# A change to a kernel

A Trainium2 kernel in raw Bass. Each change is traced through the code before it is run; then its result is given, and at the end why.

## The inputs

From the reference program:

~~~python
D_MODEL = 1024
BATCH = 1
SEQ = 256
DEPTH = 1
EPS = 1e-6
GDN_HEADS = 4
GDN_DK = 128
GDN_DV = 128
CONV_K = 4
CHUNK = 64
SWA_HEADS = 8
SWA_DH = 64
DILATED_BRANCHES = ((128, 1), (512, 4), (2048, 16))
SWA_BLOCK = 128
REL_BUCKETS = 32
REL_MAX_DIST = 2048
N_EXPERTS = 32
TOP_K = 4
D_FF = D_MODEL
SWIGLU_LIMIT = 7.0
SWIGLU_ALPHA = 1.702
MOE_BLOCK = 256
IN_WIDTHS = (GDN_HEADS * GDN_DK, GDN_HEADS * GDN_DK, GDN_HEADS * GDN_DV, GDN_HEADS * GDN_DV,
             GDN_HEADS, GDN_HEADS, SWA_HEADS * SWA_DH, SWA_HEADS * SWA_DH, SWA_HEADS * SWA_DH)
IN_DIM = sum(IN_WIDTHS)
CONV_DIM = 2 * GDN_HEADS * GDN_DK + GDN_HEADS * GDN_DV
MIX_WIDTH = GDN_HEADS * GDN_DV + SWA_HEADS * SWA_DH
kernel_name = 'hymba_gdn_dilated_swa_moe'
_drawn_inputs = setup_inputs
def setup_inputs(seed: int = 0) -> dict:
    key = jax.random.key(seed)
    ks = jax.random.split(key, 18)
    f32 = jnp.float32
    L = DEPTH
    nrm = jax.random.normal
    dt = jnp.exp(jax.random.uniform(ks[5], (L, GDN_HEADS), f32, math.log(1e-3), math.log(1e-1)))
    return {
        'x': nrm(ks[0], (BATCH, SEQ, D_MODEL), f32),
        'norm1_w': 1.0 + 0.05 * nrm(ks[1], (L, D_MODEL), f32),
        'w_in': nrm(ks[2], (L, D_MODEL, IN_DIM), f32) * D_MODEL ** -0.5,
        'conv_w': nrm(ks[3], (L, CONV_K, CONV_DIM), f32) * CONV_K ** -0.5,
        'a_log': jnp.log(jax.random.uniform(ks[4], (L, GDN_HEADS), f32, 1.0, 16.0)),
        'dt_bias': dt + jnp.log(-jnp.expm1(-dt)),
        'gdn_norm_w': 1.0 + 0.05 * nrm(ks[6], (L, GDN_DV), f32),
        'q_norm_w': 1.0 + 0.05 * nrm(ks[7], (L, SWA_DH), f32),
        'k_norm_w': 1.0 + 0.05 * nrm(ks[8], (L, SWA_DH), f32),
        'rel_bias': 0.5 * nrm(ks[9], (REL_BUCKETS, SWA_HEADS), f32),
        'w_out': nrm(ks[10], (L, MIX_WIDTH, D_MODEL), f32) * MIX_WIDTH ** -0.5,
        'norm2_w': 1.0 + 0.05 * nrm(ks[11], (L, D_MODEL), f32),
        'w_router': nrm(ks[12], (L, D_MODEL, N_EXPERTS), f32) * D_MODEL ** -0.5,
        'b_router': 0.01 * nrm(ks[13], (L, N_EXPERTS), f32),
        'w_gate_up': nrm(ks[14], (L, N_EXPERTS, D_MODEL, 2 * D_FF), f32) * D_MODEL ** -0.5,
        'b_gate_up': 0.01 * nrm(ks[15], (L, N_EXPERTS, 2 * D_FF), f32),
        'w_down': nrm(ks[16], (L, N_EXPERTS, D_FF, D_MODEL), f32) * D_FF ** -0.5,
        'b_down': 0.01 * nrm(ks[17], (L, N_EXPERTS, D_MODEL), f32),
    }
def setup_inputs(seed=0):
    import zlib
    import numpy as np
    out = dict(_drawn_inputs(seed))
    spreads = {}
    factors = {'k_norm_w': 4.171, 'b_gate_up': 8.0, 'b_down': 8.0}
    for name, (base, spread) in spreads.items():
        noise = np.random.default_rng([zlib.crc32(name.encode()), seed]).standard_normal(out[name].shape)
        drawn = base * np.exp(spread * noise) if base else spread * noise
        out[name] = __import__('jax').numpy.asarray(drawn.astype(out[name].dtype))
    for name, factor in factors.items():
        out[name] = (out[name] * factor).astype(out[name].dtype)
    return out
~~~

## The kernel

This version passes the check below. Parts that the changes do not touch are left out, as marked.

~~~python
import math
from contextlib import ExitStack
import concourse.bass as bass
import numpy as np
from concourse import mybir
ALU = mybir.AluOpType
ACT = mybir.ActivationFunctionType
AX_X = mybir.AxisListType.X
F32 = mybir.dt.float32
I32 = mybir.dt.int32
U32 = mybir.dt.uint32
P = 128
EPS = 1e-6
HG, DK = 4, 128
HS, DH = 8, 64
CONV_K = 4
BRANCHES = ((128, 1), (512, 4), (2048, 16))
# ... lines 18 to 24 stand in the diff
ABSENT = 1024.0
# ... lines 26 to 49 left out
PE_STAGES = {1, 2, 3, 4, 5, 6, 7, "K", 8, 9, 10, 11, 12, 13}
DVE_STAGES = PE_STAGES | {"M", "N"}
ACT_STAGES = {3, 4, 5, 7, 8, 9, "M", "N"}
# ... lines 53 to 63 left out
PE_DONE, DVE_DONE, ACT_DONE = (stage_counts(x) for x in (PE_STAGES, DVE_STAGES, ACT_STAGES))
# ... lines 65 to 69 left out
class Tally:
    def __init__(self, eng, sem):
        self.eng, self.sem, self.n = eng, sem, 0
    def mark(self, ins):
        ins.then_inc(self.sem, 1)
        self.n += 1
    def step(self, ins):
        self.mark(ins)
        self.eng.wait_ge(self.sem, self.n)
def hybrid_layer(nc, x, norm1_w, w_in, conv_w, a_log, dt_bias, gdn_norm_w, q_norm_w, k_norm_w,
                 rel_bias, w_out, norm2_w, w_router, b_router, w_gate_up, b_gate_up, w_down,
                 b_down, dist_table, out):
    S, D = x.shape[1], x.shape[2]
    T = S // P
    KT = D // P
# ... lines 85 to 87 left out
    MAXB = N_EXP + (S * TOP_K - N_EXP) // SLOTS + 1
# ... lines 89 to 91 left out
    with ExitStack() as ctx:
        def sb(name, shape, dt=F32):
            return ctx.enter_context(nc.sbuf_tensor(name, shape, dt))
        def sem(name):
# ... lines 96 to 105 stand in the diff
        zswa = store[:, 4 * SLOT + ZPAD:4 * SLOT + ZPAD + ZSWA].rearrange("p (u n) -> p u n", n=512)
# ... lines 107 to 115 stand in the diff
        ones = sb("ones", [P, P])
        ucum = sb("ucum", [P, P])
        ustr = sb("ustr", [P, P])
# ... lines 119 to 125 stand in the diff
        wba = gate[:, 0, S:S + KT * N_EXP].rearrange("p (k n) -> p k n", k=KT)
        brt = sb("brt", [P, N_EXP])
# ... lines 128 to 130 left out
        nrows = sb("nrows", [2 * KT, P])
        w12 = sb("w12", [P, 2 * KT])
        w2p = sb("w2p", [P, KT])
        nrm = sb("nrm", [P, 8, 32])
        rel = sb("rel", [REL_BUCKETS + 1, HS])
# ... lines 136 to 146 stand in the diff
        MAT = [dict(N=mats[:, 3 * t + 0], L=mats[:, 3 * t + 1], A=mats[:, 3 * t + 2],
                    D=zpm[:, 3 * t + 0], E=zpm[:, 3 * t + 1], F=zpm[:, 3 * t + 2],
                    G=a1m[:, 2 * t], H=a1m[:, 2 * t + 1], I=zswa[:, t], V=zswa[:, 2 + t])
               for t in range(T)]
        cw_rows = mats[0:CONV_K * 12, 5, 0:P]
# ... lines 152 to 168 stand in the diff
        SG = qk[:, 2, 0:T * 2 * SLOTS].rearrange("p (t s) -> p t s", t=T)
# ... lines 170 to 176 stand in the diff
        ex = [r3[:, 192 + 32 * t:224 + 32 * t] for t in range(T)]
# ... lines 178 to 186 stand in the diff
        fd_dram = nc.dram_tensor("bias_by_distance", [HS, P, TW], F32, kind="Internal").ap()
        ld_x = [sem(f"ld_x{t}") for t in range(T)]
        ld_nrows, ld_w2p, ld_ba, ld_small, ld_rel = (
            sem(n) for n in ("ld_nrows", "ld_w2p", "ld_ba", "ld_small", "ld_rel"))
        ld_win = [sem(f"ld_win{i}") for i in range(4)]
        ld_wout, ld_wr, ld_moe = sem("ld_wout"), sem("ld_wr"), sem("ld_moe")
        ld_tile = [sem(f"ld_tile{i}") for i in range(6)]
        st_dist, ld_bias, st_out = sem("st_dist"), sem("ld_bias"), sem("st_out")
        consts, rel_one = sem("consts"), sem("rel_one")
        dve_step, act_step, pool_step = sem("dve_step"), sem("act_step"), sem("pool_step")
        w12_psum, w12_ready, wr_ready = sem("w12_psum"), sem("w12_ready"), sem("wr_ready")
# ... lines 198 to 208 left out
        gdn_psum, gdn_dve, gdn_act = sem("gdn_psum"), sem("gdn_dve"), sem("gdn_act")
        s_psum, s_max, p_exp, p_ready, pt_psum, pt_ready, o_psum, o_ready = (
            sem(n) for n in ("s_psum", "s_max", "p_exp", "p_ready", "pt_psum", "pt_ready", "o_psum", "o_ready"))
        h_psum, h_ready, h_sq, h_rstd, hn_ready, hT_psum, hT_left, hT_right = (
            sem(n) for n in ("h_psum", "h_ready", "h_sq", "h_rstd", "hn_ready", "hT_psum", "hT_left", "hT_right"))
        lg_psum, lg_max, lg_exp, mask_ready, gates_ready, gT_psum, gT_ready = (
            sem(n) for n in ("lg_psum", "lg_max", "lg_exp", "mask_ready", "gates_ready", "gT_psum", "gT_ready"))
        cnt_psum, nb_ready, end_psum, rank_psum, rt_psum, rt_ready, tab_psum, tab_ready = (
            sem(n) for n in ("cnt_psum", "nb_ready", "end_psum", "rank_psum", "rt_psum", "rt_ready", "tab_psum",
                             "tab_ready"))
        w_used = sem("w_used")
# ... lines 220 to 227 stand in the diff
            sem(n) for n in ("xg_psum", "xg_ready", "xgT_psum", "xgT_ready", "y_ready", "acc_done",
                             "out_ready"))
        block = ctx.enter_context(nc.Block())
        win = w_in[0].rearrange("(k p) n -> p k n", p=P)
# ... lines 232 to 244 stand in the diff
            at = slot_at(2 * (j % 4))
            return store[:, at:at + 2 * SLOT].rearrange("p (k n) -> p k n", n=512)
        def heads(ap, h=HG):
            return ap.rearrange("p (h n) -> p h n", h=h)
        def wide(cols, n):
            return cols.unsqueeze(2).to_broadcast([cols.shape[0], cols.shape[1], n])
        def each_head(mask):
            return mask.unsqueeze(1).to_broadcast([P, HG, P])
        def expert_tile(e_ap, tile):
            if tile < 4:
                half, m = divmod(tile, 2)
                src = w_gate_up[0][e_ap, half * 4 * P:(half + 1) * 4 * P, :]
                return src.rearrange("a (p m i) n -> p m (a i n)", p=P, m=2)[:, m]
            half = tile - 4
            src = w_down[0][e_ap, half * 4 * P:(half + 1) * 4 * P, :]
            return src.rearrange("a (p c) n -> p (a c n)", p=P)
        def tile_dst(tile, odd=0):
            return store[:, bass.ds(slot_at(2 * tile, odd), 2 * SLOT)]
# ... lines 263 to 270 stand in the diff
                if j >= 4:
                    sp.wait_ge(z_psum, 2 * (j - 4) + 3)
                sp.dma_start(piece(j), win[:, :, c0:c0 + 512]).then_inc(ld_win[j % 4], 16)
                if j == 3:
                    sp.wait_ge(dist_ready, 1)
                    sp.dma_start(fd_dram, fdist.unsqueeze(1).to_broadcast([HS, P, TW])).then_inc(st_dist, 16)
# ... lines 277 to 280 left out
                    sp.dma_start(wout, w_out[0].rearrange("(k p) n -> p k n", p=P)).then_inc(ld_wout, 16)
# ... lines 282 to 334 stand in the diff
                sp.dma_start(out[0, t * P:(t + 1) * P, c], hx[:, t, c]).then_inc(st_out, 16)
            sp.wait_ge(st_out, 16 * 2 * T)
        @block.gpsimd
        def _(pool):
# ... lines 339 to 347 left out
            c.mark(pool.affine_select(ident[:], ident[:], [[-1, P]], ALU.not_equal, 1.0, base=0,
                                      channel_multiplier=1))
            c.mark(pool.memset(zpad[:, :, 0:CONV_K - 1], 0.0))
            c.mark(pool.affine_select(ucum[:], ones[:], [[1, P]], ALU.is_ge, 0.0, base=0,
                                      channel_multiplier=-1))
# ... lines 353 to 360 stand in the diff
            c.mark(pool.iota(col[:, 8:9], [[0, 1]], base=0, channel_multiplier=1,
                             allow_small_or_imprecise_dtypes=True))
            c.mark(pool.iota(parity[:].rearrange("p (h o) -> p h o", o=2), [[0, MAXB // 2], [1, 2]], base=0,
                             channel_multiplier=0))
# ... lines 365 to 377 left out
            for u in range(2 * T):
# ... lines 379 to 382 left out
                    pool.wait_ge(swa_ss, u - 1)
# ... lines 384 to 390 stand in the diff
            st = Tally(act, act_step)
            act.wait_ge(consts, 8)
            st.mark(act.activation(nrm[:, 0, 8:9], col[:, 2:3], ACT.Sqrt))
            xs = Tally(act, x_sq)
            for t in range(T):
                act.wait_ge(ld_x[t], 16)
# ... lines 397 to 489 left out
            gs, hs, hl, hnr, le, gtr = (Tally(act, q) for q in (gsilu, h_sq, hT_left, hn_ready, lg_exp, gT_ready))
            def square_half(t, hf):
                act.wait_ge(h_ready, 2 * t + hf + 1)
                c = slice(hf * 512, (hf + 1) * 512)
                st.step(act.activation(hn[:, t, c], hx[:, t, c], ACT.Square,
# ... lines 495 to 501 stand in the diff
                                       bias=col[:, 0:1], scale=1.0 / D))
                h_left(t)
                square_half(t, 1)
                hs.mark(act.activation(nrm[:, 1, t:t + 1], nrm[:, 0, 2 * t + 1:2 * t + 2], ACT.Sqrt,
                                       bias=nrm[:, 0, 4 + t:5 + t], scale=1.0 / D))
# ... lines 507 to 509 left out
            def exps(t):
                act.wait_ge(lg_max, t + 1)
# ... lines 512 to 518 stand in the diff
                if kind == "z":
# ... lines 520 to 551 left out
                elif kind == "T":
                    act.wait_ge(pt_psum, a + 1)
                    if a >= 2:
                        act.wait_ge(o_psum, a - 1)
# ... lines 556 to 563 left out
                    gates_turned(a)
# ... lines 565 to 573 stand in the diff
            with act.Fori(0, n_blocks) as b:
# ... lines 575 to 577 left out
                act.copy(SGT, bank[7][:, 0:S]).then_inc(SGT_ready, 1)
                act.wait_ge(xg_psum, b + 2)
                act.copy(xg, bank[6][:]).then_inc(xg_ready, 1)
                act.wait_ge(wdn_used, 2 * b + 2)
                act.copy(yb, bank[7][:]).then_inc(y_ready, 1)
        @block.vector
        def _(dve):
            st = Tally(dve, dve_step)
            Tally(dve, rel_one).mark(dve.memset(rel[REL_BUCKETS:REL_BUCKETS + 1, :], 1.0))
            dve.wait_ge(consts, 9)
            dg = Tally(dve, diag_ready)
            def rstd_diag(t):
# ... lines 590 to 597 stand in the diff
                dve.wait_ge(xT_psum, i + 1)
                xt.mark(dve.tensor_tensor(xnT[:, 4 * q:4 * q + 4, t * P:(t + 1) * P], heads(bank[i][:]),
# ... lines 600 to 608 stand in the diff
            dd = Tally(dve, dec_dve)
# ... lines 610 to 684 left out
            gr2, sr = Tally(dve, gates_ready), Tally(dve, S_ready)
            def h_add(t):
                for hf in range(2):
                    dve.wait_ge(h_psum, 2 * t + hf + 1)
                    v = hx[:, t, hf * 512:(hf + 1) * 512]
# ... lines 690 to 696 stand in the diff
                dve.wait_ge(lg_psum, t + 1)
# ... lines 698 to 706 left out
            def place(t):
                dve.wait_ge(rank_psum, t + 1)
# ... lines 709 to 711 left out
            def shares(t):
                dve.wait_ge(lg_exp, t + 1)
# ... lines 714 to 720 stand in the diff
                    if 8 <= a <= 10:
# ... lines 722 to 768 left out
                        st.step(dve.tensor_copy(m["D"], X[:]))
# ... lines 770 to 774 left out
                        st.step(dve.tensor_copy(m["D"], Y[:]))
# ... lines 776 to 781 left out
                        gdn.mark(dve.tensor_copy(m["D"], Y[:]))
                    elif s == "K":
                        st.step(dve.tensor_tensor(heads(m["I"]), heads(Y[:]), wide(gd[:, 10, t], P), ALU.mult))
# ... lines 785 to 792 left out
                            st.mark(dve.tensor_tensor(heads(m["I"]), heads(Y[:]), wide(gd[:, 8, t], P), ALU.mult))
# ... lines 794 to 799 left out
                            gdn.mark(dve.tensor_copy(m["D"], X[:]))
                        else:
                            st.step(dve.tensor_tensor(heads(m["F"]), heads(Y[:]), wide(gd[:, 7, t], P), ALU.mult))
                            gdn.mark(dve.tensor_tensor(m["D"], X[:], m["F"], ALU.add))
# ... lines 804 to 810 left out
                        st.step(dve.tensor_tensor(heads(m["D"]), heads(m["D"]), wide(nrm[:, 6, 4 * t:4 * t + 4], P),
                                                  ALU.mult))
                        gdn.mark(dve.tensor_tensor(m["D"], m["D"], gate[:, t], ALU.mult))
# ... lines 814 to 859 left out
            st.step(dve.tensor_scalar(more, cnt, float(SLOTS), None, ALU.is_gt))
            for j in range(2, S // SLOTS):
# ... lines 862 to 873 stand in the diff
            st.step(dve.tensor_scalar(oh, iota_b[:], beg, None, ALU.is_ge))
            st.step(dve.scalar_tensor_tensor(out=oh, in0=iota_b[:], scalar=end, in1=oh, op0=ALU.is_lt,
# ... lines 876 to 884 left out
            dve.wait_ge(nbl_psum, 1)
            tr.mark(dve.tensor_copy(nbl[0:1, 0:MAXB], bank[1][0:1, 128:128 + MAXB]))
            shares(1)
            dve.wait_ge(tab_psum, 1)
# ... lines 889 to 895 stand in the diff
                for t in range(T):
                    ins = dve.tensor_scalar(SEL[:, t, :], slot2[:, 0, :], RM[:, t, bass.ds(b + 1, 1)], None,
                                            ALU.is_equal)
                ins.then_inc(S_ready, 1)
# ... lines 900 to 909 left out
                dve.scalar_tensor_tensor(out=up, in0=up, scalar=1.0, in1=gt, op0=ALU.add,
                                         op1=ALU.mult).then_inc(dve_step, 1)
# ... lines 912 to 915 left out
                dve.tensor_tensor(gt.rearrange("q (c r) -> q r c", c=4), up.rearrange("q (r c) -> q r c", c=4),
# ... lines 917 to 926 stand in the diff
                v = hx[:, t, hf * 512:(hf + 1) * 512]
                dve.tensor_tensor(v, bank[i][:], v, ALU.add).then_inc(out_ready, 1)
        @block.tensor
# ... lines 930 to 940 stand in the diff
                pe.wait_ge(diag_ready, t + 1)
                for k in range(4):
# ... lines 943 to 949 stand in the diff
                if i >= 3:
# ... lines 951 to 1040 left out
            def project(i, ks):
                t, hf = divmod(i, 2)
                for k in ks:
                    lhsT = mix_gdn[:, k] if k < HG else mix_swa[:, k - HG]
# ... lines 1045 to 1056 stand in the diff
                for k in range(4):
# ... lines 1058 to 1073 stand in the diff
                         skip_group_check=True)
# ... lines 1075 to 1077 left out
                if t:
# ... lines 1079 to 1088 stand in the diff
                    halved = ("y", a, None) in ORDER
# ... lines 1090 to 1095 left out
                    continue
# ... lines 1097 to 1109 stand in the diff
                    continue
# ... lines 1111 to 1243 left out
            pe.wait_ge(gdn_dve, DVE_DONE[1, 13])
# ... lines 1245 to 1267 stand in the diff
                last.then_inc(xgT_psum, 1)
            pe.wait_ge(nb_ready, 1)
# ... lines 1270 to 1278 stand in the diff
                        last = mm(bank[2 * t + hf][:], SGT[SLOTS * hf:SLOTS * (hf + 1), t * P:(t + 1) * P],
                                  yb[SLOTS * hf:SLOTS * (hf + 1), :], start=False, stop=False,
                                  skip_group_check=True)
                        if final:
                            last.then_inc(acc_done, 1)
# ... lines 1284 to 1308 stand in the diff
                    mm(dst[SLOTS * hf:SLOTS * (hf + 1), :], oh_cur[N_EXP * c:N_EXP * (c + 1), :],
                       bgu[N_EXP * c:N_EXP * (c + 1), :], start=True, stop=False)
# ... lines 1311 to 1318 stand in the diff
                                  store[:, slot_at(k, odd) + c0:slot_at(k, odd) + c0 + 512], start=False, stop=k == KT - 1)
                    if k % 2:
                        last.then_inc(wgu_used, 1)
                    if first and k == 0:
# ... lines 1323 to 1340 stand in the diff
                for f in range(KT):
                    if f % 4 == 0:
                        pe.wait_ge(ld_tile[4 + f // 4], 16 * (b + 1))
# ... lines 1344 to 1348 left out
                    if f % 4 == 3:
                        last.then_inc(wdn_used, 1)
            def expert_block(b, odd):
                gate_up(b, odd)
                pe.wait_ge(y_ready, b)
# ... lines 1354 to 1362 stand in the diff
            with pe.Fori(0, (two_less + 1) >> 1) as pair:
# ... lines 1364 to 1367 left out
            pe.wait_ge(y_ready, n_blocks)
# ... lines 1369 to 1388 left out
~~~

## The check

Each version is built for the chip and then run in the instruction-level simulator with its race detector on. The run must end, and the outputs must be finite and agree with the reference within bounds. A version can fail by a data race, a semaphore race, a deadlock, NaN or inf, wrong values, a read of memory that it has not written, or a refusal by the build. The simulator fills memory that was never written with NaN and refuses most reads of bytes that still belong to an earlier tile.

## Change 1, to the kernel above

~~~diff
--- before.py
+++ after.py
@@ -18,7 +18,7 @@
 REL_BUCKETS, REL_MAX_DIST = 32, 2048
 N_EXP, TOP_K = 32, 4
 LIMIT, ALPHA = 7.0, 1.702
-EARLY_BLOCKS = 8
+EARLY_BLOCKS = 6
 SLOTS = 64
 MASKED = -1e30
 FAR = 1e30
@@ -96,10 +96,11 @@
             return ctx.enter_context(nc.semaphore(name))
         SLOT = 2048
         ZPAD, ZSWA, MATS = 12 * (S + 4), 3 * T * 512, 6 * 512
-        store = sb("store", [P, 4 * SLOT + ZPAD + ZSWA + MATS + 10 * SLOT])
+        store = sb("store", [P, 4 * SLOT + ZPAD + ZSWA + MATS + 12 * SLOT])
         REST = 4 * SLOT + ZPAD + ZSWA + MATS
         END = REST + 8 * SLOT
-        assert ZPAD + ZSWA + MATS >= 4 * SLOT + 3 * S
+        SIDE = END + 2 * SLOT
+        assert ZPAD + ZSWA + MATS >= 4 * SLOT + 1024
         hx = sb("hx", [P, T, D])
         arena1 = sb("arena1", [P, T, D])
         arena2 = store[:, END:END + KT * S].rearrange("p (k s) -> p k s", k=KT)
@@ -107,9 +108,9 @@
         qkT = sb("qkT", [P, 2, HS // 2, S])
         zpad = store[:, 4 * SLOT:4 * SLOT + ZPAD].rearrange("p (c s) -> p c s", c=12)
         conv = sb("conv", [P, 12, S])
-        gate = sb("gate", [P, T, HG * DK])
-        bias = sb("bias", [P, HS, S])
-        sc = sb("sc", [P, 2, 512])
+        bias = store[:, SIDE:SIDE + SLOT].rearrange("p (h s) -> p h s", h=HS)
+        gate = store[:, SIDE + SLOT:SIDE + SLOT + D].rearrange("p (t n) -> p t n", t=T)
+        sc = store[:, SIDE + SLOT + D:SIDE + 2 * SLOT].rearrange("p (g n) -> p g n", g=2)
         pt = store[:, END + SLOT + D:END + 2 * SLOT].rearrange("p (g n) -> p g n", g=2)
         mats = store[:, REST - MATS:REST].rearrange("p (m n) -> p m n", n=512)
         ident = sb("ident", [P, P])
@@ -119,7 +120,6 @@
         m_in, m_out, m_tri = (gate[:, 1, P * i:P * (i + 1)] for i in range(3))
         slot2 = sb("slot2", [P, 2, SLOTS])
         rep4 = sb("rep4", [N_EXP, P])
-        iota_e = sb("iota_e", [P, N_EXP])
         iota_b = sb("iota_b", [N_EXP, MAXB])
         col = sb("col", [P, 64])
         gd = sb("gd", [P, 12, T, HG])
@@ -136,11 +136,12 @@
         parity = sb("parity", [1, MAXB], I32)
         nbl = sb("nbl", [1, 64], I32)
         hn = arena1
-        xnT, hnT = arena2, arena2
+        xnT = arena2
+        hnT = conv[:, 0:HG].rearrange("p c s -> p (c s)").rearrange("p (k n) -> p k n", n=P)
         diag = [sc[:, t, 0:P] for t in range(T)]
         junk = bias[:].rearrange("p h s -> p (h s)").rearrange("p (t d) -> p t d", t=T)
         baT, fold = gate[:, 0, 0:S], nrm[:, 7, 16:16 + 2 * HG]
-        mix_gdn, mix_swa = arena2[:, 0:HG], conv[:, 2 * HG:3 * HG]
+        mix_gdn, mix_swa = conv[:, HG:2 * HG], conv[:, 2 * HG:3 * HG]
         ug = arena1[:, 0, :].rearrange("p (t n) -> p t n", t=T)
         a1m = arena1[:].rearrange("p t d -> p (t d)").rearrange("p (m n) -> p m n", n=512)
         zpm = store[:, 4 * SLOT:4 * SLOT + 6 * 512].rearrange("p (m n) -> p m n", n=512)
@@ -152,17 +153,14 @@
         fdist = pt[0:HS, 0, 0:TW]
         dtab = pt[0:REL_BUCKETS + 1, 1, 0:TW]
         wout = store[:, REST + 4 * SLOT:REST + 8 * SLOT].rearrange("p (k n) -> p k n", n=D)
-        bgu = bias[:].rearrange("p h s -> p (h s)")[:, 0:512]
-        bdn = gate[0:N_EXP].rearrange("p t d -> p (t d)")
-        wr = sc[:, 0, 0:KT * N_EXP].rearrange("p (k e) -> p k e", e=N_EXP)
+        bgu = store[:, REST - 512:REST]
         cv = conv[:].rearrange("p c s -> p (c s)").rearrange("p (m n) -> p m n", n=512)
         xg, xgT, gt, up, sg, actT = (cv[:, m] for m in range(6))
         qk = qkT[:].rearrange("p a b s -> p (a b s)").rearrange("p (m n) -> p m n", n=512)
         yb = qk[:, 0]
+        wr = yb[:, 0:KT * N_EXP].rearrange("p (k e) -> p k e", e=N_EXP)
+        bdn = yb[:, KT * N_EXP:2 * KT * N_EXP]
         xg_rows = xg.rearrange("q (p i) -> q i p", i=4)
-        xgT_parts = xgT.rearrange("p (i h s) -> p h i s", i=4, h=2)
-        hn_rows = [[hn[:, t, h * 512:(h + 1) * 512].rearrange("q (p i) -> q i p", i=4) for h in range(2)]
-                   for t in range(T)]
         SGT = qk[:, 1, 0:S]
         SEL = qk[:, 1, S:S + T * SLOTS].rearrange("p (t s) -> p t s", t=T)
         oh_cur = qk[:, 1, S + T * SLOTS:S + T * SLOTS + SLOTS]
@@ -170,7 +168,7 @@
         RM = qk[:, 2, 256:256 + T * MAXB].rearrange("p (t b) -> p t b", t=T)
         GB = qk[:, 2, 256 + T * MAXB:256 + 2 * T * MAXB].rearrange("p (t b) -> p t b", t=T)
         r3 = qk[:, 3]
-        late = store[:, REST - 3 * S:REST]
+        tables = store[0:N_EXP, REST - 1024:REST - 512]
         top = [r3[:, 16 * t:16 * t + 8] for t in range(T)]
         lg = [r3[:, 32 + 40 * t:32 + 40 * t + N_EXP + 4] for t in range(T)]
         left = [r3[:, 112 + 40 * t:112 + 40 * t + N_EXP + 4] for t in range(T)]
@@ -178,9 +176,11 @@
         gone = [r3[:, 256 + 32 * t:288 + 32 * t] for t in range(T)]
         mask = [r3[:, 384 + 32 * t:416 + 32 * t] for t in range(T)]
         rm = [r3[:, 448 + 32 * t:480 + 32 * t] for t in range(T)]
-        gates = [qk[:, 2, 32 * t:32 * t + 32] for t in range(T)]
-        oh, ohr, since = (late[0:N_EXP, 64 * i:64 * i + MAXB] for i in range(3))
-        rmT, gT = late[0:N_EXP, S:2 * S], late[0:N_EXP, 2 * S:3 * S]
+        gates = [r3[:, 320 + 32 * t:352 + 32 * t] for t in range(T)]
+        gates4 = [qk[:, 2, P * t:P * (t + 1)] for t in range(T)]
+        oh, ohr, since = (tables[:, 64 * i:64 * i + MAXB] for i in range(3))
+        gT = [conv[:, HG + t, 0:P] for t in range(T)]
+        rmT = conv[0:N_EXP, HG + T:HG + 2 * T, 0:P]
         more, end, beg = (col[0:N_EXP, c:c + 1] for c in (24, 25, 26))
         bank = [ctx.enter_context(nc.psum_tensor(f"bank{i}", [P, 512], F32)) for i in range(8)]
         swa_s = [bank[5], bank[6]]
@@ -220,8 +220,7 @@
         wgu_used, wdn_used = sem("wgu_used"), sem("wdn_used")
         g_min, sig_ready, act_ready, actT_psum, actT_ready = (
             sem(n) for n in ("g_min", "sig_ready", "act_ready", "actT_psum", "actT_ready"))
-        xg0_psum, xg0_ready, nbl_psum, rmT_ready = (
-            sem(n) for n in ("xg0_psum", "xg0_ready", "nbl_psum", "rmT_ready"))
+        nbl_psum, rmT_ready = sem("nbl_psum"), sem("rmT_ready")
         S_ready, SG_ready, oh_ready, SGT_psum, SGT_ready = (
             sem(n) for n in ("S_ready", "SG_ready", "oh_ready", "SGT_psum", "SGT_ready"))
         xg_psum, xg_ready, xgT_psum, xgT_ready, y_ready, acc_done, out_ready = (
@@ -232,13 +231,12 @@
         PIECES = [512, 0, 1024, C_SWA, C_SWA + 512, C_SWA + 1024, C_GATE]
         CONV_AT = {1: 4, 2: 6, 3: 0, 4: 2, 5: 8, 6: 10}
         H_BANK = [0, 1, 5, 6]
-        XG0_BANK = [0, 6]
         L2_SQ = [sc[:, 0], sc[:, 1], a1m[:, 2], a1m[:, 3]]
         L2_BANK = [2, 3, 0, 1]
         def slot_at(slot, odd=0):
             if slot < 4:
                 return slot * SLOT + odd * 4 * SLOT
-            if slot < 6:
+            if slot < 8:
                 return REST + (slot - 4) * SLOT + odd * 8 * SLOT
             return REST + (slot - 4) * SLOT
         def piece(j):
@@ -263,8 +261,7 @@
         @block.sync
         def _(sp):
             sp.dma_start(hx[:, 0, :], x[0, 0:P, :]).then_inc(ld_x[0], 16)
-            sp.dma_start(nrows[0:KT, :], norm1_w.rearrange("a (k p) -> (a k) p", p=P)).then_inc(ld_nrows, 16)
-            sp.dma_start(nrows[KT:2 * KT, :], norm2_w.rearrange("a (k p) -> (a k) p", p=P)).then_inc(ld_nrows, 16)
+            sp.dma_start(hx[:, 1, :], x[0, P:2 * P, :]).then_inc(ld_x[1], 16)
             sp.dma_start(dtab, dist_table).then_inc(ld_rel, 16)
             sp.dma_start(cw_rows, conv_w[0].rearrange("i (c p) -> (i c) p", p=P)).then_inc(ld_rel, 16)
             for j, c0 in enumerate(PIECES):
@@ -282,53 +279,56 @@
             for i in (3, 0, 1, 2):
                 sp.wait_ge(z_psum, 2 * (3 if i == 3 else 4 + i) + 3)
                 sp.dma_start(tile_dst(i), expert_tile(slice(0, 1), i)).then_inc(ld_tile[i], 16)
-            sp.wait_ge(pt_psum, 5)
+            sp.wait_ge(s_psum, 6)
             sp.dma_start(wr, w_router[0].rearrange("(k p) e -> p k e", p=P)).then_inc(ld_wr, 16)
-            sp.wait_ge(s_max, 6)
+            for c in range(4):
+                sp.dma_start(bdn[N_EXP * c:N_EXP * (c + 1), :], b_down[0][:, c * S:(c + 1) * S]).then_inc(ld_moe, 16)
+            sp.wait_ge(o_psum, 6)
+            sp.dma_start(tile_dst(2, 1), expert_tile(slice(1, 2), 2)).then_inc(ld_tile[2], 16)
+            sp.wait_ge(gdn_dve, DVE_DONE[1, 12])
+            sp.dma_start(tile_dst(1, 1), expert_tile(slice(1, 2), 1)).then_inc(ld_tile[1], 16)
             for c in range(4):
                 sp.dma_start(bgu[N_EXP * c:N_EXP * (c + 1), :], b_gate_up[0][:, c * 512:(c + 1) * 512]
                              ).then_inc(ld_moe, 16)
-            sp.wait_ge(o_psum, 6)
-            sp.wait_ge(gdn_dve, DVE_DONE[1, 12])
-            sp.dma_start(tile_dst(1, 1), expert_tile(slice(1, 2), 1)).then_inc(ld_tile[1], 16)
+            sp.wait_ge(s_max, 6)
+            sp.wait_ge(pt_psum, 6)
             sp.wait_ge(gdn_dve, DVE_DONE[1, "N"])
-            sp.dma_start(bdn, b_down[0]).then_inc(ld_moe, 16)
+            sp.dma_start(tile_dst(3, 1), expert_tile(slice(1, 2), 3)).then_inc(ld_tile[3], 16)
+            sp.wait_ge(gdn_psum, PE_DONE[1, 13])
+            sp.dma_start(tile_dst(0, 1), expert_tile(slice(1, 2), 0)).then_inc(ld_tile[0], 16)
             sp.wait_ge(w_used, 1)
             sp.dma_start(tile_dst(5), expert_tile(slice(0, 1), 5)).then_inc(ld_tile[5], 16)
             sp.wait_ge(h_psum, 2 * T)
             sp.dma_start(tile_dst(4), expert_tile(slice(0, 1), 4)).then_inc(ld_tile[4], 16)
-            sp.dma_start(tile_dst(0, 1), expert_tile(slice(1, 2), 0)).then_inc(ld_tile[0], 16)
-            sp.wait_ge(lg_psum, T)
-            sp.dma_start(tile_dst(2, 1), expert_tile(slice(1, 2), 2)).then_inc(ld_tile[2], 16)
             sp.wait_ge(tab_ready, 3)
-            sp.wait_ge(consts, 21)
+            sp.wait_ge(consts, 20)
             n_blocks = sp.value_load(nbl[0:1, MAXB:MAXB + 1], min_val=N_EXP, max_val=NB_MAX)
             def expert_of(b):
                 return sp.value_load(nbl[0:1, bass.ds(b, 1)], min_val=0, max_val=N_EXP - 1)
-            def load_sets(m, lag):
-                e = expert_of(m + (2 - lag))
-                odd = sp.value_load(parity[0:1, bass.ds(m + (2 - lag), 1)], min_val=0, max_val=1)
-                loads = sp.snap(16 * m + (32 - 16 * lag))
-                for i in range(3):
-                    sp.wait_ge(wgu_used, 4 * m + (i + 1 - 4 * lag))
-                    sp.wait_ge(ld_tile[i], loads)
-                    sp.dma_start(tile_dst(i, odd), expert_tile(bass.ds(e, 1), i)).then_inc(ld_tile[i], 16)
-            def load_rest(m, lag):
-                e = expert_of(m + (1 - lag))
-                for i in range(3, 6):
-                    if i == 3:
-                        sp.wait_ge(wgu_used, 4 * m + (4 - 4 * lag))
-                    else:
-                        sp.wait_ge(wdn_used, 2 * m + (i - 3 - 2 * lag))
-                    sp.dma_start(tile_dst(i), expert_tile(bass.ds(e, 1), i)).then_inc(ld_tile[i], 16)
+            def load_block(m, ahead):
+                e_next, e = expert_of(m + 1), expert_of(m)
+                odd = sp.value_load(parity[0:1, bass.ds(m + 1, 1)], min_val=0, max_val=1)
+                for i in range(5):
+                    if i == ahead:
+                        for hf in range(2):
+                            sp.wait_ge(wdn_used, 2 * m + (hf - 1))
+                            sp.dma_start(tile_dst(4 + hf), expert_tile(bass.ds(e, 1), 4 + hf)
+                                         ).then_inc(ld_tile[4 + hf], 16)
+                    if i < 4:
+                        sp.wait_ge(wgu_used, 4 * m + (i - 3))
+                        sp.wait_ge(ld_tile[i], 16 * m + 16)
+                        sp.dma_start(tile_dst(i, odd), expert_tile(bass.ds(e_next, 1), i)).then_inc(ld_tile[i], 16)
             with sp.Fori(1, EARLY_BLOCKS + 1) as b:
-                load_sets(b, 1)
-                load_rest(b, 1)
-            with sp.Fori(EARLY_BLOCKS + 1, n_blocks - 1) as b:
-                load_rest(b, 1)
-                load_sets(b, 1)
+                load_block(b, 4)
+            for k in (3, 2, 1):
+                load_block(EARLY_BLOCKS + 4 - k, k)
+            with sp.Fori(EARLY_BLOCKS + 4, n_blocks - 1) as b:
+                load_block(b, 0)
             two_less = sp.value_load(nbl[0:1, MAXB + 1:MAXB + 2], min_val=N_EXP - 2, max_val=NB_MAX - 2)
-            load_rest(two_less, 0)
+            e_last = expert_of(two_less + 1)
+            for hf in range(2):
+                sp.wait_ge(wdn_used, 2 * two_less + (hf + 1))
+                sp.dma_start(tile_dst(4 + hf), expert_tile(bass.ds(e_last, 1), 4 + hf)).then_inc(ld_tile[4 + hf], 16)
             for i in range(2 * T):
                 t, c = i // 2, slice((i % 2) * 512, (i % 2 + 1) * 512)
                 sp.wait_ge(out_ready, i + 1)
@@ -353,8 +353,6 @@
             c.mark(pool.affine_select(ustr[:], ones[:], [[1, P]], ALU.is_gt, 0.0, base=0,
                                       channel_multiplier=-1))
             c.mark(pool.iota(slot2[:], [[0, 2], [1, SLOTS]], base=0, channel_multiplier=0,
-                             allow_small_or_imprecise_dtypes=True))
-            c.mark(pool.iota(iota_e[:], [[1, N_EXP]], base=0, channel_multiplier=0,
                              allow_small_or_imprecise_dtypes=True))
             c.mark(pool.iota(iota_b[:], [[1, MAXB]], base=0, channel_multiplier=0,
                              allow_small_or_imprecise_dtypes=True))
@@ -384,7 +382,8 @@
                 sq.mark(pool.tensor_tensor(sc[:, u % 2], zswa[:, u], zswa[:, u], ALU.mult))
         @block.scalar
         def _(act):
-            act.dma_start(hx[:, 1, :], x[0, P:2 * P, :]).then_inc(ld_x[1], 16)
+            act.dma_start(nrows[0:KT, :], norm1_w.rearrange("a (k p) -> (a k) p", p=P)).then_inc(ld_nrows, 16)
+            act.dma_start(nrows[KT:2 * KT, :], norm2_w.rearrange("a (k p) -> (a k) p", p=P)).then_inc(ld_nrows, 16)
             act.dma_start(rel[0:REL_BUCKETS, :], rel_bias).then_inc(ld_rel, 16)
             act.wait_ge(consts, 1)
             act.dma_start(wba[:, :, 0:2 * HG], win[:, :, C_BA:C_BA + 2 * HG]).then_inc(ld_ba, 16)
@@ -495,7 +494,9 @@
                                        accum_out=nrm[:, 0, 2 * t + hf:2 * t + hf + 1]))
             def h_left(t):
                 act.wait_ge(hT_psum, 2 * t + 1)
-                hl.mark(act.copy(hnT[:, 4:8, t * P:(t + 1) * P], heads(bank[2 * t][:])))
+                if t:
+                    act.wait_ge(lg_psum, t)
+                hl.mark(act.copy(hnT[:, 0:4], heads(bank[2 * t][:])))
             def h_sums(t):
                 square_half(t, 0)
                 st.step(act.activation(nrm[:, 0, 4 + t:5 + t], nrm[:, 0, 2 * t:2 * t + 1], ACT.Identity,
@@ -512,7 +513,7 @@
                 le.mark(act.activation(ex[t], lg[t][:, 0:N_EXP], ACT.Exp, bias=nrm[:, 7, t:t + 1]))
             def gates_turned(t):
                 act.wait_ge(gT_psum, t + 1)
-                gtr.mark(act.copy(gT[:, t * P:(t + 1) * P], bank[7][0:N_EXP, t * P:(t + 1) * P]))
+                gtr.mark(act.copy(gT[t], bank[7][:, t * P:(t + 1) * P]))
             def fetch_table(func):
                 st.step(act.activation(nrm[:, 0, 8:9], col[:, 2:3], func))
             for kind, a, s in ORDER:
@@ -565,9 +566,11 @@
             h_sums(1)
             h_normed(1)
             exps(1)
+            act.wait_ge(xg_psum, 1)
+            Tally(act, xg_ready).mark(act.copy(xg, bank[6][:]))
+            act.wait_ge(rt_psum, 1)
+            Tally(act, rmT_ready).mark(act.copy(rmT, bank[3][0:N_EXP, 0:S].rearrange("e (t n) -> e t n", t=T)))
             fetch_table(ACT.Sigmoid)
-            act.wait_ge(rt_psum, 1)
-            Tally(act, rmT_ready).mark(act.copy(rmT, bank[3][0:N_EXP, 0:S]))
             gates_turned(1)
             act.wait_ge(tab_ready, 6)
             n_blocks = act.value_load(nbl[0:1, MAXB:MAXB + 1], min_val=N_EXP, max_val=NB_MAX)
@@ -590,8 +593,6 @@
                 dve.wait_ge(x_sq, t + 1)
                 st.step(dve.reciprocal(nrm[:, 1, 2 + t:3 + t], nrm[:, 1, t:t + 1]))
                 dg.mark(dve.tensor_scalar(diag[t], ident[:], nrm[:, 1, 2 + t:3 + t], None, ALU.mult))
-            dve.wait_ge(w12_psum, 1)
-            Tally(dve, w12_ready).step(dve.tensor_copy(w12[:], bank[4][:, 0:2 * KT]))
             xt = Tally(dve, xnT_ready)
             def turned_x(i):
                 t, q = divmod(i, 2)
@@ -600,9 +601,11 @@
                                           wide(w12[:, 4 * q:4 * q + 4], P), ALU.mult))
             rstd_diag(0)
             rstd_diag(1)
+            dve.wait_ge(w12_psum, 1)
+            Tally(dve, w12_ready).step(dve.tensor_copy(w12[:], bank[4][:, 0:2 * KT]))
             for i in range(2 * T):
                 turned_x(i)
-            dve.wait_ge(consts, 21)
+            dve.wait_ge(consts, 20)
             st.mark(dve.tensor_scalar(own[:], iota_b[:], col[0:N_EXP, 8:9], None, ALU.is_equal))
             st.mark(dve.tensor_copy(rep4[:].rearrange("e (c f) -> e c f", c=4),
                                     ident[0:N_EXP, 0:N_EXP].unsqueeze(1).to_broadcast([N_EXP, 4, N_EXP])))
@@ -690,7 +693,7 @@
                     hr.mark(dve.tensor_tensor(v, bank[H_BANK[2 * t + hf]][:], v, ALU.add))
             def h_right(t):
                 dve.wait_ge(hT_psum, 2 * t + 2)
-                hrt.mark(dve.tensor_copy(hnT[:, 0:4, t * P:(t + 1) * P], heads(bank[2 * t + 1][:])))
+                hrt.mark(dve.tensor_copy(hnT[:, 4:8], heads(bank[2 * t + 1][:])))
             def router(t):
                 dve.wait_ge(h_sq, t + 1)
                 hrr.step(dve.reciprocal(nrm[:, 1, 2 + t:3 + t], nrm[:, 1, t:t + 1]))
@@ -714,7 +717,9 @@
                 st.step(dve.tensor_tensor(gates[t], ex[t], mask[t], ALU.mult))
                 st.step(dve.reduce_sum(nrm[:, 7, 2 + t:3 + t], gates[t], AX_X))
                 st.step(dve.reciprocal(nrm[:, 7, 4 + t:5 + t], nrm[:, 7, 2 + t:3 + t]))
-                gr2.mark(dve.tensor_scalar(gates[t], gates[t], nrm[:, 7, 4 + t:5 + t], None, ALU.mult))
+                gr2.mark(dve.tensor_scalar(gates4[t].rearrange("p (c e) -> p c e", c=4),
+                                           gates[t].unsqueeze(1).to_broadcast([P, 4, N_EXP]),
+                                           nrm[:, 7, 4 + t:5 + t], None, ALU.mult))
             n_exp = 0
             for kind, a, s in ORDER:
                 if kind == "z":
@@ -862,12 +867,13 @@
                 ins = dve.scalar_tensor_tensor(out=more, in0=cnt, scalar=float(j * SLOTS), in1=more,
                                                op0=ALU.is_gt, op1=ALU.add)
                 (st.step if j < S // SLOTS - 1 else nb.mark)(ins)
-            xr0 = Tally(dve, xg0_ready)
+            w2_wide = w2p[:].rearrange("p (h i) -> p i h", i=4).unsqueeze(3).to_broadcast([P, 4, 2, SLOTS])
+            def turned_rows():
+                return dve.tensor_tensor(xgT.rearrange("p (i h s) -> p i h s", i=4, h=2),
+                                         bank[6][:].rearrange("p (i h s) -> p i h s", i=4, h=2), w2_wide, ALU.mult)
             dve.wait_ge(ld_w2p, 16)
-            for h in range(2):
-                dve.wait_ge(xg_psum if h else xg0_psum, 1)
-                xr0.mark(dve.tensor_tensor(xgT_parts[:, h], bank[XG0_BANK[h]][:, 0:4 * SLOTS].rearrange(
-                    "p (i s) -> p i s", i=4), wide(w2p[:, 4 * h:4 * h + 4], SLOTS), ALU.mult))
+            dve.wait_ge(xgT_psum, 1)
+            turned_rows().then_inc(xgT_ready, 1)
             dve.wait_ge(end_psum, 1)
             tr = Tally(dve, tab_ready)
             st.step(dve.tensor_scalar(col[0:N_EXP, 25:27], bank[2][0:N_EXP, 1:3], float(N_EXP), None, ALU.add))
@@ -889,7 +895,6 @@
             tr.mark(dve.tensor_copy(RM, bank[2][:, 0:T * MAXB].rearrange("p (t b) -> p t b", t=T)))
             tr.mark(dve.tensor_copy(oh4[:], bank[2][:, 256:256 + MAXB]))
             tr.step(dve.tensor_copy(GB, bank[2][:, 128:128 + T * MAXB].rearrange("p (t b) -> p t b", t=T)))
-            w2_wide = w2p[:].rearrange("p (h i) -> p i h", i=4).unsqueeze(3).to_broadcast([P, 4, 2, SLOTS])
             n_blocks = dve.value_load(nbl[0:1, MAXB:MAXB + 1], min_val=N_EXP, max_val=NB_MAX)
             with dve.Fori(0, n_blocks) as b:
                 dve.wait_ge(xg_psum, b + 1)
@@ -917,10 +922,8 @@
                                   sg.rearrange("q (r c) -> q r c", c=4), ALU.mult).then_inc(act_ready, 1)
                 dve.wait_ge(actT_psum, b + 1)
                 dve.tensor_copy(actT, bank[4][:]).then_inc(actT_ready, 1)
-                dve.wait_ge(xgT_psum, b + 1)
-                dve.tensor_tensor(xgT.rearrange("p (i h s) -> p i h s", i=4, h=2),
-                                  bank[6][:].rearrange("p (i h s) -> p i h s", i=4, h=2), w2_wide, ALU.mult
-                                  ).then_inc(xgT_ready, 1)
+                dve.wait_ge(xgT_psum, b + 2)
+                turned_rows().then_inc(xgT_ready, 1)
             for i in range(2 * T):
                 t, hf = divmod(i, 2)
                 dve.wait_ge(acc_done, i + 1)
@@ -930,11 +933,8 @@
         def _(pe):
             mm, tp = pe.matmul, pe.transpose
             pe.wait_ge(consts, 2)
-            for _ in range(11):
+            for _ in range(9):
                 mm(bank[7][:, 0:S], ones[:], ones[:].unsqueeze(1).to_broadcast([P, 2, P]), start=True, stop=True)
-            pe.wait_ge(consts, 9)
-            pe.wait_ge(ld_nrows, 32)
-            Tally(pe, w12_psum).mark(tp(bank[4][:, 0:2 * KT], nrows[:], ident[0:2 * KT, 0:2 * KT]))
             xt = Tally(pe, xT_psum)
             for i in range(2 * T):
                 t, q = divmod(i, 2)
@@ -943,7 +943,10 @@
                     ins = mm(bank[i][:, k * P:(k + 1) * P], hx[:, t, (4 * q + k) * P:(4 * q + k + 1) * P],
                              diag[t], start=True, stop=True)
                 xt.mark(ins)
-            pe.wait_ge(consts, 21)
+                if i == 0:
+                    pe.wait_ge(ld_nrows, 32)
+                    Tally(pe, w12_psum).mark(tp(bank[4][:, 0:2 * KT], nrows[:], ident[0:2 * KT, 0:2 * KT]))
+            pe.wait_ge(consts, 20)
             z = Tally(pe, z_psum)
             def ring_bank(user):
                 i = RING.index(user)
@@ -1045,12 +1048,15 @@
                     last = mm(bank[H_BANK[i]][:], lhsT[:, t * P:(t + 1) * P],
                               wout[:, k, hf * 512:(hf + 1) * 512], start=k == HG, stop=k == HG - 1)
                 return last
-            def open_mixture(t, halves):
+            def open_mixture(t):
                 pe.wait_ge(gT_ready, t + 1)
-                for hf in halves:
-                    mm(bank[2 * t + hf][:], gT[:, t * P:(t + 1) * P], bdn[:, hf * 512:(hf + 1) * 512],
-                       start=True, stop=False, skip_group_check=True)
-            ht, lp, rk, gtp, x0 = (Tally(pe, q) for q in (hT_psum, lg_psum, rank_psum, gT_psum, xg0_psum))
+                for c in range(4):
+                    rows = slice(N_EXP * c, N_EXP * (c + 1))
+                    mm(bank[2 * t + c // 2][:, (c % 2) * S:(c % 2 + 1) * S], gT[t][rows, :], bdn[rows, :],
+                       start=c % 2 == 0, stop=False, skip_group_check=True)
+            def keep_clock():
+                mm(bank[0][:, 0:S], ones[:], ones[:].unsqueeze(1).to_broadcast([P, 2, P]), start=True, stop=True)
+            ht, lp, rk, gtp = (Tally(pe, q) for q in (hT_psum, lg_psum, rank_psum, gT_psum))
             def turn(i):
                 t, q = divmod(i, 2)
                 pe.wait_ge(h_ready, i + 1)
@@ -1058,16 +1064,17 @@
                     c = (4 * q + k) * P
                     ins = tp(bank[i][:, k * P:(k + 1) * P], hx[:, t, c:c + P], ident[:])
                 ht.mark(ins)
-            def logits(t):
-                pe.wait_ge(wr_ready, 1)
-                if t:
-                    pe.wait_ge(S_ready, t)
-                for k in range(KT):
-                    if k % 4 == 0:
-                        pe.wait_ge(hT_right if k else hT_left, t + 1)
-                    ins = mm(bank[4][:, 32 * t:32 * t + N_EXP], hnT[:, (k + 4) % KT, t * P:(t + 1) * P], wr[:, k, :],
+            def logits(t, half):
+                if half == 0:
+                    pe.wait_ge(wr_ready, 1)
+                    if t:
+                        pe.wait_ge(S_ready, t)
+                pe.wait_ge(hT_right if half else hT_left, t + 1)
+                for k in range(4 * half, 4 * half + 4):
+                    ins = mm(bank[4][:, 32 * t:32 * t + N_EXP], hnT[:, k], wr[:, k, :],
                              start=k == 0, stop=k == KT - 1)
-                lp.mark(ins)
+                if half:
+                    lp.mark(ins)
             def ranks(t):
                 pe.wait_ge(mask_ready, t + 1)
                 ins = mm(bank[1][:, 32 * t:32 * t + N_EXP], ustr[:], mask[t], start=t == 0, stop=True,
@@ -1079,10 +1086,10 @@
                     for i in range(T):
                         ins = mm(bank[2][0:N_EXP, 8:9], mask[i], ones[:, 0:1], start=i == 0, stop=i == T - 1)
                     Tally(pe, cnt_psum).mark(ins)
-            def gather0(t, h, parts=range(4)):
-                for i in parts:
-                    ins = mm(bank[XG0_BANK[h]][:, i * SLOTS:(i + 1) * SLOTS], hn_rows[t][h][:, i], SEL[:, t, :],
-                             start=t == 0 and i == 0, stop=t == T - 1, skip_group_check=True)
+            def gather(t):
+                for hf in range(2):
+                    ins = mm(bank[6][SLOTS * hf:SLOTS * (hf + 1), :], SEL[:, t, :],
+                             hn[:, t, hf * 512:(hf + 1) * 512], start=t == 0, stop=t == T - 1)
                 return ins
             for kind, a, s in ORDER:
                 if kind in "yz":
@@ -1097,13 +1104,14 @@
                 if kind == "B":
                     pe.wait_ge(o_ready, 6)
                     pe.wait_ge(gates_ready, a + 1)
-                    gtp.mark(tp(bank[7][0:N_EXP, a * P:(a + 1) * P], gates[a], ident[:]))
+                    gtp.mark(tp(bank[7][:, a * P:(a + 1) * P], gates4[a], ident[:]))
                     continue
                 if kind == "H":
                     turn(a)
                     continue
                 if kind == "L":
-                    logits(a)
+                    logits(a, 0)
+                    logits(a, 1)
                     continue
                 if kind == "M":
                     ranks(a)
@@ -1245,23 +1253,19 @@
             project(3, range(2))
             turn(2)
             hp.mark(project(3, range(2, HG)))
+            logits(1, 0)
+            turn(3)
+            keep_clock()
+            logits(1, 1)
             pe.wait_ge(S_ready, 1)
             pe.wait_ge(hn_ready, 1)
-            gather0(0, 0)
-            turn(3)
-            logits(1)
-            gather0(0, 1)
+            gather(0)
+            keep_clock()
             ranks(1)
+            keep_clock()
             pe.wait_ge(hn_ready, T)
             pe.wait_ge(S_ready, T)
-            x0.mark(gather0(1, 0))
-            gather0(1, 1).then_inc(xg_psum, 1)
-            def gather():
-                for t in range(T):
-                    for hf in range(2):
-                        last = mm(bank[6][SLOTS * hf:SLOTS * (hf + 1), :], SEL[:, t, :],
-                                  hn[:, t, hf * 512:(hf + 1) * 512], start=t == 0, stop=t == T - 1)
-                last.then_inc(xg_psum, 1)
+            gather(1).then_inc(xg_psum, 1)
             def gather_flip():
                 for c in range(4):
                     last = tp(bank[6][:, c * P:(c + 1) * P], xg_rows[:, c], ident[:])
@@ -1270,9 +1274,8 @@
             mm(bank[2][0:N_EXP, 1:2], ucum[0:N_EXP, 0:N_EXP], more, start=True, stop=True)
             mm(bank[2][0:N_EXP, 2:3], ustr[0:N_EXP, 0:N_EXP], more, start=True, stop=True)
             Tally(pe, end_psum).mark(mm(bank[2][0:1, 4:5], ones[0:N_EXP, 0:1], more, start=True, stop=True))
-            for t in range(T):
-                ins = tp(bank[3][0:N_EXP, t * P:(t + 1) * P], rm[t], ident[:])
-            Tally(pe, rt_psum).mark(ins)
+            pe.wait_ge(xg_ready, 1)
+            gather_flip()
             def combine(final=False):
                 for t in range(T):
                     for hf in range(2):
@@ -1284,25 +1287,28 @@
             def block_table():
                 pe.wait_ge(rt_ready, 1)
                 Tally(pe, nbl_psum).mark(mm(bank[1][0:1, 128:128 + MAXB], col[0:N_EXP, 8:9], oh, start=True, stop=True))
+                for t in range(T):
+                    ins = tp(bank[3][0:N_EXP, t * P:(t + 1) * P], rm[t], ident[:])
+                Tally(pe, rt_psum).mark(ins)
             def slot_tables():
                 pe.wait_ge(gates_ready, T)
-                gtp.mark(tp(bank[7][0:N_EXP, P:2 * P], gates[1], ident[:]))
+                gtp.mark(tp(bank[7][:, P:2 * P], gates4[1], ident[:]))
                 pe.wait_ge(rmT_ready, 1)
                 pe.wait_ge(gT_ready, T)
                 for t in range(T):
                     c = slice(t * MAXB, (t + 1) * MAXB)
-                    mm(bank[2][:, c], rmT[:, t * P:(t + 1) * P], oh, start=True, stop=False)
+                    mm(bank[2][:, c], rmT[:, t], oh, start=True, stop=False)
                     mm(bank[2][:, c], ones[0:N_EXP, :], ohr, start=False, stop=True)
-                    mm(bank[2][:, 128 + t * MAXB:128 + (t + 1) * MAXB], gT[:, t * P:(t + 1) * P], oh,
+                    mm(bank[2][:, 128 + t * MAXB:128 + (t + 1) * MAXB], gT[t][0:N_EXP, :], oh,
                        start=True, stop=True)
                 ins = mm(bank[2][:, 256:256 + MAXB], rep4[:], oh, start=True, stop=True)
                 Tally(pe, tab_psum).mark(ins)
             def gate_up(b, odd):
                 first = isinstance(b, int)
                 if first:
-                    pe.wait_ge(ld_moe, 16 * 5)
+                    pe.wait_ge(ld_moe, 16 * 8)
                 else:
-                    pe.wait_ge(xgT_ready, b)
+                    pe.wait_ge(xgT_ready, b + 1)
                 pe.wait_ge(oh_ready, b + 1)
                 order = [(bank[4], 0, 0), (bank[4], 1, 512), (bank[5], 0, 1024), (bank[5], 1, 1536)]
                 for c, (dst, hf, c0) in enumerate(order):
@@ -1311,8 +1317,8 @@
                 for k in range(KT):
                     if k % 2 == 0:
                         pe.wait_ge(ld_tile[k // 2], 16 * (b + 1))
-                    if first and k % 4 == 0:
-                        pe.wait_ge(xg0_ready, k // 4 + 1)
+                    if first and k == 0:
+                        pe.wait_ge(xgT_ready, 1)
                     c = (k % 4) * P + (k // 4) * SLOTS
                     for dst, hf, c0 in order:
                         last = mm(dst[SLOTS * hf:SLOTS * (hf + 1), :], xgT[:, c:c + SLOTS],
@@ -1323,18 +1329,23 @@
                         block_table()
                     if first and k == 3:
                         slot_tables()
+                    if first and k == 5:
+                        pe.wait_ge(tab_ready, 6)
+                        open_mixture(0)
+                        open_mixture(1)
             def rest(b):
                 pe.wait_ge(SG_ready, b + 1)
                 for t in range(T):
                     last = tp(bank[7][:, t * P:(t + 1) * P], SG[:, t, :], ident[:])
                 last.then_inc(SGT_psum, 1)
                 pe.wait_ge(S_ready, b + T + 1)
-                gather()
+                gather(0)
+                gather(1).then_inc(xg_psum, 1)
                 pe.wait_ge(act_ready, b + 1)
                 for c in range(4):
                     last = tp(bank[4][:, c * P:(c + 1) * P], gt[:, c * P:(c + 1) * P], ident[:])
                 last.then_inc(actT_psum, 1)
-                pe.wait_ge(xg_ready, b + 1)
+                pe.wait_ge(xg_ready, b + 2)
                 gather_flip()
                 pe.wait_ge(actT_ready, b + 1)
                 pe.wait_ge(SGT_ready, b + 1)
@@ -1354,9 +1365,6 @@
                 combine()
                 rest(b)
             gate_up(0, 0)
-            pe.wait_ge(tab_ready, 6)
-            open_mixture(0, (0, 1))
-            open_mixture(1, (0, 1))
             rest(0)
             n_blocks = pe.value_load(nbl[0:1, MAXB:MAXB + 1], min_val=N_EXP, max_val=NB_MAX)
             two_less = pe.value_load(nbl[0:1, MAXB + 1:MAXB + 2], min_val=N_EXP - 2, max_val=NB_MAX - 2)
~~~

### Trace

1. The hunks, in diff order.
   - `EARLY_BLOCKS` 8→6.
   - `store` gains two SLOTs and `SIDE` is named.
   - `bias`, `gate`, `sc` move into `store`; `iota_e` goes.
   - `hnT` becomes conv chunks 0:4, `mix_gdn` conv 4:8, `bgu` the last 512 of mats.
   - `wr` and `bdn` go into `yb`; `tables` replaces `late`; `gates`, `gates4`, `gT`, `rmT` move.
   - The xg0 semaphores go, and `slot_at` gives tile 3 an odd copy.
   - SP start loads, waits and the block loop are rewritten.
   - Pool consts drop from 21 to 20, and the nrows DMAs move to ACT.
   - ACT: `h_left` wait, whole `gT`, first `xg` copy, later `rmT`.
   - DVE: w12 later, `h_right` halves, `gates4`, `turned_rows`.
   - PE: fewer warmups, w12 later, `keep_clock` on bank 0, split logits, gather through bank 6, rt transposes inside `block_table`, four-way `open_mixture` at k==5.

2. Space. Removed tensors: gate 1024, bias 2048, sc 1024, iota_e 32 floats. Added: 4096. The sum shrinks by 32 floats. ZPAD+ZSWA+MATS = 3120+3072+3072 = 9264 against 8192+1024 = 9216, so the assert holds. Odd tiles 0 and 1 end at 4·SLOT+8192, `tables` starts at 4·SLOT+8240 and `bgu` at 4·SLOT+8752: no overlap. Tile 2 odd is END..END+2·SLOT and tile 3 odd is SIDE..SIDE+2·SLOT, the end of `store`.

3. Does the new load loop cover every block? `load_block(m)` loads tiles 0..3 of m+1 and 4, 5 of m. Trips: m=1..6, then 7, 8, 9 with ahead 3, 2, 1, then 10..n_blocks-2, and the tail loads 4, 5 of n_blocks-1. All covered.
   - For m=1, tile i of block 2 (even copy) waits `wgu_used >= i+1`, block 0's use. A middle m=9, i=2 waits 35 = 4·8+3, block 8's third.
   - Tile 4 of m waits `wdn_used` 2m-1, the first half of block m-1; tile 5 waits 2m.
   - `ld_tile[i] >= 16*m+16` counts both prior loads, and all four odd copies are preloaded, so m=1 sees 32. One load at a time is in flight per semaphore.
   - Does `ahead` cause a cycle? Every `wgu_used` and `wdn_used` wait is on block m-1's work, whose loads are already issued, and the `ld_tile` waits are on loads already issued. None.

4. Preloads over live data.
   - Tile 2 odd covers arena2 and `pt` after `o_psum` 6. `xnT` is dead, since the earlier `z_psum` wait for i=2 is 15; `mix_gdn` and `hnT` have left arena2, and `pt` is read before each `o_psum`.
   - Tile 3 odd covers `bias`, `gate`, `sc`: `s_max` 6 and `pt_psum` 6 cover the attention users, and DVE_DONE[1,"N"] follows the `gate[:, t]` multiply.
   - Tile 0 odd covers zpm, after PE_DONE[1,13].
   - `bgu` lands on MAT[1]'s A after DVE_DONE[1,12]; the stage 13 operands are left out.
   - `wr` and `bdn` land on qkT's query half after `s_psum` 6, the unit count that `o_psum` 6 and `o_ready` 6 also use.

5. Constants. The dropped iota lowers the count, and the printed final waits drop 21→20. PE's `consts, 9` wait is gone; is `ident` ordered before the w12 transpose? PE waits `diag_ready` 1, which DVE marks after its own `consts, 9`. ld_nrows still counts 32. DVE now waits w12 after both diagonals, and PE needs only diagonal 0 before w12: no cycle.

6. `hnT` is single-buffered. `h_left(1)` waits `lg_psum` 1. `h_right(1)` waits `hT_psum` 4; turn(3) is issued after logits(0), and the Trainium skill's tensor engine page says matmuls complete in program order. `logits(1,0)` waits `hT_left` 2, which needs turn(2), already issued. Turn(3) then waits `h_ready` 4, which needs project(3), also issued. The remaining question is whether GDN t=1 still reads the q chunks conv 0:4 when `h_left(0)` and `h_right(0)` write them. ORDER and the stage operands are left out, so this stays open.

7. `mix_gdn` in conv 4:8 writes token columns t. `gT[t]` is chunks 4 and 5 columns 0:128 and `rmT` chunks 6 and 7 columns 0:128, the t=0 mixture, read by project(0) and (1) before the router for t=0. `gt` and `up` overlay them but are written only after gate_up(0), where k=3 and k=5 are the last readers.

8. `keep_clock` writes bank 0. Its last reader, the ACT copy for `hT_left` 1, was waited on in logits(0,1). The mixture opens it later with start=True.

9. First gather. Bank 6 held project(3), read before `h_ready` 4, which turn(3) waits on. gather(0) then gather(1) accumulate on separate 64-partition halves; `xg_psum`=1, ACT copy, `xg_ready`=1, flip, `xgT_psum`=1, `xgT_ready`=1. In trip b: `xg_psum` b+2, `xg_ready` b+2, `xgT_psum` b+2, gate_up waits `xgT_ready` b+1. All line up through the last trip. `xg` and `xgT` overlay `hnT`, whose readers precede gather(1).

10. Small tables. `gates` uses r3 320:384, between `gone` (ends 320) and `mask` (384). `gates4` overlays SG, written only after `tab_psum`, which follows both transposes. The rm transposes in bank 3 follow `hT_right` 2, and ACT reaches `rt_psum` before `gates_turned(1)`, matching PE's order. No cycle: DVE waits `nbl_psum`, marked before them.

11. `open_mixture`: `bdn` row group c holds columns 256c, and `gT[t]` repeats the gates in four row groups, so the product is right. start at c=0 and 2 clears the bank bits; c=1 and 3 overwrite on cleared bits in other columns. `tab_ready` 6 and `rmT_ready` free banks 1 to 3. `bdn` is covered by `ld_moe` 128 = 16·8. Row groups 0 and 32 write one bank back to back. The Trainium skill's PSUM page reports collisions for different row tiles in one bank and quadrant; whether this check models two writes of one engine is not shown. This is a possible fault, not a certain one.

12. Weighing: the counts and lifetimes in the printed lines close. The riskiest new access is `hnT` over the conv q chunks, whose deciding ORDER is unseen; its reuse between tokens is closed by `act.wait_ge(lg_psum, t)` in `h_left` and by `hT_psum` 4 in `h_right(1)`. The row-tile pair comes second. The forecast is a pass.

Verdict before the run: it passes the check (chance of passing: 68 in 100).

### Result

The version failed with a data race.

~~~text
PsumBankConflict: PSUM bank conflict (core 0): PE WRITE(bank0) and the earlier PE WRITE(bank0) both use PSUM bank 0, partitions 0-31, and nothing orders them: the earlier instruction is PE instruction #612 and engine PE is only synchronized with PE instructions through #603. PSUM collision: two Tensor Engine matmuls from different row tiles (stationary operands at SBUF partitions 0 and 32, tiling mode 32x128) write the same PSUM bank quadrant (partitions 0-127 and 0-127) without ordering. The PE array runs different row tiles of one tiling mode concurrently; on trn2 this is NRT error 1004 (PSUM_COLLISION) at 4 or more fp32 columns per matmul and silently wrong sums at 1-2 columns.
Prior Instruction I-2451 :  PE Matmult wait:S[gT_ready]>=1 out=[dt.float32@bank0_set:[[512, 128], [1, 256]]] in=[dt.float32@qkT_set+256:[[2048, 32], [1, 256]], dt.float32@conv_set+1024:[[3072, 32], [1, 128]]] start_tensor_calc=True stop_tensor_calc=False tile_size=(32, 128) tile_position=(0, 0) 
Current Instruction I-2452 :  PE Matmult out=[dt.float32@bank0_set+256:[[512, 128], [1, 256]]] in=[dt.float32@qkT_set+65792:[[2048, 32], [1, 256]], dt.float32@conv_set+99328:[[3072, 32], [1, 128]]] start_tensor_calc=False stop_tensor_calc=False tile_size=(32, 128) tile_position=(32, 0) 
~~~

## Trying a fix

Step 11 named this fault but left it as a possibility. I-2451 is the c=0 matmul of `open_mixture(0)`, at row tile 0; I-2452 is c=1, at row tile 32, 256 columns along in bank 0. PE is synchronized only through #603, before #612. A repair must order or remove each such pair.

~~~diff
--- before.py
+++ after.py
@@ -221,5 +221,5 @@
         g_min, sig_ready, act_ready, actT_psum, actT_ready = (
             sem(n) for n in ("g_min", "sig_ready", "act_ready", "actT_psum", "actT_ready"))
-        nbl_psum, rmT_ready = sem("nbl_psum"), sem("rmT_ready")
+        nbl_psum, rmT_ready, mix_open = sem("nbl_psum"), sem("rmT_ready"), sem("mix_open")
         S_ready, SG_ready, oh_ready, SGT_psum, SGT_ready = (
             sem(n) for n in ("S_ready", "SG_ready", "oh_ready", "SGT_psum", "SGT_ready"))
@@ -1049,10 +1049,13 @@
                               wout[:, k, hf * 512:(hf + 1) * 512], start=k == HG, stop=k == HG - 1)
                 return last
+            mo = Tally(pe, mix_open)
             def open_mixture(t):
                 pe.wait_ge(gT_ready, t + 1)
-                for c in range(4):
+                for c in (0, 2, 1, 3):
                     rows = slice(N_EXP * c, N_EXP * (c + 1))
-                    mm(bank[2 * t + c // 2][:, (c % 2) * S:(c % 2 + 1) * S], gT[t][rows, :], bdn[rows, :],
-                       start=c % 2 == 0, stop=False, skip_group_check=True)
+                    ins = mm(bank[2 * t + c // 2][:, (c % 2) * S:(c % 2 + 1) * S], gT[t][rows, :], bdn[rows, :],
+                             start=c % 2 == 0, stop=False, skip_group_check=True)
+                    if c == 2:
+                        mo.step(ins)
             def keep_clock():
                 mm(bank[0][:, 0:S], ones[:], ones[:].unsqueeze(1).to_broadcast([P, 2, P]), start=True, stop=True)
~~~

For each t the row tiles 0 and 64 open two different banks; PE then waits for the c=2 matmul, which completes after c=0, before row tiles 32 and 96 enter those banks. The new semaphore counts 1, then 2, on PE alone, so no cycle arises. start still clears each bank before its second half. `combine` keeps one row tile per bank. The main risk is a hidden fault in the later block loop, whose printed counts close. Chance of passing: 82 in 100.

The patched version passed the check.

The run confirms that the order closes the conflict in all four banks, with the rest of the program passing; the patched version was not run on a chip. The patch cures the fault and keeps the four-way split of `bdn`. It adds two waits on PE, one per `t`. One wait after the even groups of both `t` would also order every pair. No other printed place needs mending.

## Why change 1 failed

The deciding rule is on the Trainium skill's PSUM page: different row tiles of one tiling mode may not write one bank and quadrant at the same time, and software must order them. Disjoint columns and issue order give no protection.

A chip would be harmed: the page measured error 1004 at 4 or more fp32 columns, and each write here has 256. In the kernel before the change, one matmul per bank, all with operands from partition 0, protected these lines.

The trace in hindsight. Step 11 reached the place and let it go: "This is a possible fault, not a certain one." The page it cites already settled the chip's behaviour, and the check as stated covers data races. `c // 2` with no wait between made the collision certain. The same step argued from the row-group layout and the cleared written-bits; neither orders the writes, and the step named only row groups 0 and 32, not 64 and 96.

Step 12 then ranked this second, below an unproved `hnT` worry, and forecast a pass. Step 6's open `hnT` question did not fail in the patched version.

A useful contrast was printed: the `bgu` matmuls also use four row groups, but two that share a bank write `SLOTS * hf:SLOTS * (hf + 1)`, different quadrants.

Step 8 names the wrong call: `hT_left` 1 is waited on in `logits(0, 0)`, while `logits(0, 1)` waits on `hT_right`. Both precede `keep_clock`, so its conclusion stands.

The recounted numbers of steps 2 to 4 (32 floats, 9264, 35, 15) hold. Step 3's "One load at a time is in flight per semaphore" is shown only for the loop: no printed line waits on `ld_tile` between the two preloads of tiles 0 to 3. The check did not fail there.

To carry over. When a change splits a small-K matmul over partition groups, list start partition, bank and output quadrant for each piece; writes from two different row tiles of one tiling mode into one bank and quadrant with nothing ordering them are a fault, whatever their columns or issue order.
